# A change to a kernel

A Trainium2 kernel in raw Bass. Each change is traced through the code before it is run; then its result is given, and at the end why.

## The inputs

From the reference program:

~~~python
D_MODEL = 2048
BATCH = 1
SEQ = 256
DEPTH = 1
MEM_LEN = 256
MEM_HEADS = 4
MEM_HEAD_DIM = D_MODEL // MEM_HEADS
BLOCK_Q = 128
SB_HEADS = 8
SB_HEAD_DIM = D_MODEL // 16
SB_WIDTH = SB_HEADS * SB_HEAD_DIM
DIFF_HEADS = 8
DIFF_V_DIM = D_MODEL // 16
DIFF_QK_DIM = DIFF_V_DIM // 2
DIFF_Q_WIDTH = DIFF_HEADS * 2 * DIFF_QK_DIM
DIFF_WIDTH = DIFF_HEADS * DIFF_V_DIM
MIX_WIDTH = SB_WIDTH + DIFF_WIDTH
IN_SPLITS = (SB_WIDTH, SB_WIDTH, SB_WIDTH, DIFF_Q_WIDTH, DIFF_Q_WIDTH, DIFF_WIDTH)
IN_WIDTH = sum(IN_SPLITS)
ROPE_DIM = DIFF_QK_DIM // 4
ROPE_THETA = 500000.0
PEER_HEADS = 8
N_KEYS = 128
N_EXPERTS = N_KEYS * N_KEYS
PEER_TOPK = 16
PEER_QUERY_DIM = 256
PEER_HALF = PEER_QUERY_DIM // 2
PEER_TOKEN_BLOCK = 128
LN_EPS = 1e-5
RMS_EPS = 1e-6
DEEPNORM_ALPHA = (2 * DEPTH) ** 0.25
DEEPNORM_BETA = (8 * DEPTH) ** -0.25
kernel_name = "hybrid_stickbreak_diffattn_peer_deepnorm"
_drawn_inputs = setup_inputs
def setup_inputs(seed: int = 0) -> dict:
    key = jax.random.key(seed)
    ks = jax.random.split(key, 24)
    f32 = jnp.float32
    beta = DEEPNORM_BETA
    nrm = lambda k, shape: jax.random.normal(k, shape, dtype=f32)
    col_scale = jnp.concatenate([jnp.ones((2 * SB_WIDTH,), f32), beta * jnp.ones((SB_WIDTH,), f32),
                                 jnp.ones((2 * DIFF_Q_WIDTH,), f32), beta * jnp.ones((DIFF_WIDTH,), f32)])
    mkv_scale = jnp.concatenate([jnp.ones((D_MODEL,), f32), beta * jnp.ones((D_MODEL,), f32)])
    return {
        "x": nrm(ks[0], (BATCH, SEQ, D_MODEL)),
        "mem": nrm(ks[1], (BATCH, MEM_LEN, D_MODEL)),
        "w_in": nrm(ks[2], (DEPTH, D_MODEL, IN_WIDTH)) * (D_MODEL ** -0.5) * col_scale,
        "sb_norm_gain": 1.0 + 0.02 * nrm(ks[3], (DEPTH, SB_HEADS, SB_HEAD_DIM)),
        "df_lambda": 0.1 * nrm(ks[4], (DEPTH, 4, DIFF_QK_DIM)),
        "df_subln_gain": 1.0 + 0.02 * nrm(ks[5], (DEPTH, DIFF_V_DIM)),
        "w_o": nrm(ks[6], (DEPTH, MIX_WIDTH, D_MODEL)) * (MIX_WIDTH ** -0.5) * beta,
        "ln1_gain": 1.0 + 0.02 * nrm(ks[7], (DEPTH, D_MODEL)),
        "ln1_bias": 0.02 * nrm(ks[8], (DEPTH, D_MODEL)),
        "w_mq": nrm(ks[9], (DEPTH, D_MODEL, D_MODEL)) * (D_MODEL ** -0.5),
        "w_mkv": nrm(ks[10], (DEPTH, D_MODEL, 2 * D_MODEL)) * (D_MODEL ** -0.5) * mkv_scale,
        "w_mo": nrm(ks[11], (DEPTH, D_MODEL, D_MODEL)) * (D_MODEL ** -0.5) * beta,
        "ln2_gain": 1.0 + 0.02 * nrm(ks[12], (DEPTH, D_MODEL)),
        "ln2_bias": 0.02 * nrm(ks[13], (DEPTH, D_MODEL)),
        "w_pq": nrm(ks[14], (DEPTH, D_MODEL, PEER_HEADS * PEER_QUERY_DIM)) * (D_MODEL ** -0.5),
        "peer_sub_keys": nrm(ks[15], (DEPTH, 2, N_KEYS, PEER_HALF)) * (PEER_HALF ** -0.5),
        "peer_u": nrm(ks[16], (DEPTH, N_EXPERTS, D_MODEL)) * (D_MODEL ** -0.5),
        "peer_v": nrm(ks[17], (DEPTH, N_EXPERTS, D_MODEL)) * beta,
        "ln3_gain": 1.0 + 0.02 * nrm(ks[18], (DEPTH, D_MODEL)),
        "ln3_bias": 0.02 * nrm(ks[19], (DEPTH, D_MODEL)),
    }
def setup_inputs(seed=0):
    import zlib
    import numpy as np
    out = dict(_drawn_inputs(seed))
    spreads = {}
    factors = {'df_lambda': 3.234,
     'ln3_gain': 23.036,
     'ln3_bias': 23.541,
     'df_subln_gain': 2.676,
     'sb_norm_gain': 2.927}
    for name, (base, spread) in spreads.items():
        noise = np.random.default_rng([zlib.crc32(name.encode()), seed]).standard_normal(out[name].shape)
        drawn = base * np.exp(spread * noise) if base else spread * noise
        out[name] = __import__('jax').numpy.asarray(drawn.astype(out[name].dtype))
    for name, factor in factors.items():
        out[name] = (out[name] * factor).astype(out[name].dtype)
    return out
~~~

## The kernel

This version passes the check below. Parts that the changes do not touch are left out, as marked.

~~~python
import math
from collections import namedtuple
from contextlib import ExitStack
import concourse.bass as bass
from concourse import mybir
F32 = mybir.dt.float32
F32R = mybir.dt.float32r
U32 = mybir.dt.uint32
ALU = mybir.AluOpType
ACT = mybir.ActivationFunctionType
AX_X = mybir.AxisListType.X
P = 128
BANK = 512
# ... lines 14 to 21 left out
        self.eng, self.sem, self.base, self.n = eng, sem, 0, 0
# ... lines 23 to 33 left out
def layer_program(nc, x, mem, w_in, sb_gain, df_lambda, df_gain, w_o, ln1_g, ln1_b, w_mq, w_mkv,
                  w_mo, ln2_g, ln2_b, w_pq, sub_keys, peer_u, peer_v, ln3_g, ln3_b, rope, out):
    D = x.shape[2]
    NT = x.shape[1] // P
    T = NT * P
    KB = D // P
    SK = 2
    NS = KB // SK
    NP = D // BANK
# ... lines 43 to 50 left out
    MB = KB // MH
    SB_SCALE, DF_SCALE, M_SCALE = DH ** -0.5, QD ** -0.5, (D // MH) ** -0.5
    assert (P, T, KB, NP) == (DH, 2 * P, 16, 4) and NKEY == P and PH == SBH == 8
# ... lines 54 to 61 left out
    with ExitStack() as ctx:
        def sb(name, cols, dt=F32):
            return ctx.enter_context(nc.sbuf_tensor(name, [P, cols], dt))
        def sem(name):
            return ctx.enter_context(nc.semaphore(name))
        RC = NT * D
        RAW, SPLIT = 8, 4
        SC = SK * BANK
        base = -(-nc.sbuf_base // 32) * 32
        TEMPS = 5632
        MASKS = 3 * P + T
        arena = sb("arena", 7 * RC + (RAW + 2 * SPLIT) * SC + TEMPS + MASKS + SBW)
        def at(name, col, cols, dt=F32):
            return nc.alloc_sbuf_tensor_at(name, [P, cols], dt, offset=base + 4 * col)
        RING = (RAW + 2 * SPLIT) * SC
# ... lines 77 to 83 stand in the diff
        sbg = at("sb_gains", TA + TEMPS, SBW)
        masks = at("masks", TA + TEMPS + SBW, MASKS)
        before, neg_after, neg_ones = [masks[:, n * P:(n + 1) * P] for n in range(3)]
        causal = masks[:, 3 * P:3 * P + T]
        split_ring = at("split_ring", RAW * SC, 2 * SPLIT * SC, F32R)
        def blocks(r):
            return r[:, :].rearrange("p (k t) -> p k t", k=KB)
        def rows(r):
            return r[:, :].rearrange("p (t n) -> p t n", t=NT)
        def parts(hi, lo):
            return [[r[:, k * T:(k + 1) * T] for k in range(KB)] for r in (hi, lo)]
        def mixed_rest(k):
            kind, b, hh = k // SBH, k % SBH // 2, k % 2
# ... lines 97 to 106 stand in the diff
        df_qk = rows(r3)
        gain_b, bias_b = r4[:, 0:D], r4[:, D:2 * D]
        x_in, mkT, x2 = rows(r5), blocks(r5), rows(r5)
        mem_in, mv, key_scores = rows(r6), rows(r6), rows(r6)
        def slots(r, n, first=0):
            return [r[:, (first + s) * SC:(first + s + 1) * SC] for s in range(n)]
        raw, w_hi, w_lo = slots(ring, RAW), slots(split_ring, SPLIT), slots(split_ring, SPLIT, SPLIT)
        UW = KB // 2 * P
# ... lines 115 to 127 left out
        u_raw = [at(f"u_raw{s}", HOME[5] + s * UW, UW) for s in range(US)]
        u_t = [at(f"u_turned{s}", HOME[5] + (US + s) * UW, UW) for s in range(US)]
        u_lo = [at(f"u_lo{s}", HOME[5] + (US + s) * UW, UW, F32R) for s in range(US)]
        u_hi = [at(f"u_hi{s}", HOME[5] + (2 * US + s) * UW, UW, F32R) for s in range(US)]
        E = at("experts", 0, NKEY * ET)
# ... lines 133 to 136 left out
        r0_end, r1_end, r5_end = HOME[0] + RC, HOME[1] + RC, HOME[5] + RC
        v_raw = [at("v_raw0", HOME[0] + 2 * HALF, HALF), at("v_raw1", HOME[5] + HALF, HALF),
                 at("v_raw2", HOME[5], HALF), at("v_raw3", HOME[1] + 2 * HALF, HALF)]
        v_hi = [at("v_hi0", HOME[5] + 2 * HALF, HALF, F32R), at("v_hi1", HOME[3] + 2 * HALF, HALF, F32R)]
        v_lo = [at("v_lo0", TA + TEMPS + SBW // 2, HALF, F32R), at("v_lo1", HOME[3] + 3 * HALF, HALF, F32R)]
        e_pair = [at("e_pair0", TA + 4096, 2 * PAIR, F32R), at("e_pair1", r5_end - HALF, 2 * PAIR, F32R)]
        g_pair = [at(f"g_pair{s}", r0_end - HALF + s * PAIR, PAIR) for s in range(2)]
# ... lines 144 to 146 left out
        out_t = [[at("first_out_t0", r0_end - HALF, HALF), at("first_out_t1", r1_end - HALF, HALF)],
                 [at(f"second_out_t{n}", 5 * RC + n * HALF, HALF) for n in range(2)]]
        out_turned = at("out_turned", 2 * RC, 2 * HALF)
        dumped = at("dumped", 5 * RC + 2 * HALF, HALF)
        x2_back, y_out = rows(at("x2_back", 0, RC)), rows(at("y_out", RC, RC))
        ends = at("last_gain_bias", 2 * RC, 2 * D)
        gain3_b, bias3_b = ends[:, 0:D], ends[:, D:2 * D]
        lines = [r3[:, 0:D], ta[:, 0:D], ta[:, D:2 * D]]
        x2_lines = line_sum = r1[:, 0:D]
        held_hi, held_lo = [[at(f"held_{n}{j}", 3 * RC + (2 * j + m) * HALF, HALF, F32R) for j in range(HELD_V)]
# ... lines 157 to 217 left out
        ps = ctx.enter_context(nc.psum_tensor("ps", [P, 8, BANK], F32))
        def bank(b, n=1):
            return ps[:, b:b + n, :].rearrange("p b c -> p (b c)")
        x_landed = [sem(f"x_landed{q}") for q in range(NP)]
        mem_landed, small_landed = sem("mem_landed"), sem("small_landed")
        w_landed = [sem(f"w_landed{s}") for s in range(RAW)]
        hi_ready, lo_ready, w_used = sem("hi_ready"), sem("lo_ready"), sem("w_used")
        first_half_done = sem("first_half_done")
        pool_step, dve_step, act_step = sem("pool_step"), sem("dve_step"), sem("act_step")
# ... lines 227 to 232 stand in the diff
        e_ready, sp_ready = sem("e_ready"), sem("sp_ready")
        s_ready, stick_ready = sem("s_ready"), sem("stick_ready")
        smax_ready, p_ready, wexp_in, wexp_out = sem("smax_ready"), sem("p_ready"), sem("wexp_in"), sem("wexp_out")
        w_ready, pw_ready = sem("w_ready"), sem("pw_ready")
        o_ready, pT_ready, pT_copied = sem("o_ready"), sem("pT_ready"), sem("pT_copied")
        ss_ready, ms_ready, rms_ready, o_normed = sem("ss_ready"), sem("ms_ready"), sem("rms_ready"), sem("o_normed")
        do_ready, oT_ready, oT_hi, oT_copied = sem("do_ready"), sem("oT_ready"), sem("oT_hi"), sem("oT_copied")
# ... lines 240 to 267 left out
        PS = 2 * NS
        IN_PAIRS = w_in.shape[2] // (2 * BANK)
        MKV0 = IN_PAIRS
        WO0 = MKV0 + w_mkv.shape[2] // (2 * BANK)
# ... lines 272 to 275 left out
        CREDIT = 2
        HELD = 3
        QUERY_LOADS = PQ0 * (PS // RAW)
        block = ctx.enter_context(nc.Block())
        @block.sync
        def _(sp):
            def load_x(qs):
                for q in qs:
                    cols = slice(q * BANK, (q + 1) * BANK)
                    sp.dma_start(x_in[:, :, cols], x_rows[:, :, cols]).then_inc(x_landed[q], 16)
            def load_pair(w, i, pair, first=False):
                for j in range(PS):
                    if not (first and j < RAW):
                        sp.wait_ge(lo_ready, pair * PS + (j + 1 - RAW))
                    cols = w[0][:, bass.ds(i * 2 * BANK + (j // NS) * BANK, BANK)]
                    src = cols.rearrange("(s k p) n -> s p k n", s=NS, p=P)[j % NS]
                    dst = raw[j % RAW].rearrange("p (k n) -> p k n", k=SK)
# ... lines 293 to 298 left out
            with sp.Fori(1, IN_PAIRS) as i:
                load_pair(w_in, i, i)
            for w, first_pair in ((w_mkv, MKV0), (w_o, WO0), (w_mq, MQ0), (w_mo, MO0)):
                with sp.Fori(0, w.shape[2] // (2 * BANK)) as i:
                    load_pair(w, i, i + first_pair)
            def load_query_weights(pair, js):
                rows_of = w_pq[0].rearrange("(m q k s) n -> m q s k n", m=2, q=4, k=KB // 2)
                for j in js:
                    sp.wait_ge(lo_ready, (PQ0 + pair) * PS + (j + 1 - RAW))
                    m, k = j % NS // 4, SK * (j % 4)
                    cols = slice((2 * pair + j // NS) * BANK, (2 * pair + j // NS + 1) * BANK)
                    for q in range(4):
                        dst = raw[j % RAW][32 * q:32 * q + 32, :].rearrange("p (k n) -> p k n", k=SK)
                        sp.dma_start(dst, rows_of[m][q][:, k:k + SK, cols]).then_inc(w_landed[j % RAW], 16)
# ... lines 313 to 317 left out
            load_query_weights(0, range(12, PS))
            load_query_weights(1, range(PS))
# ... lines 320 to 333 left out
            with sp.Fori(0, (UNITS - 8) // 6 - 0) as n:
# ... lines 335 to 368 left out
            with sp.Fori(1, PASS_PAIRS // 2 - 1) as i:
# ... lines 370 to 373 left out
            with sp.Fori(0, PASS_PAIRS // 2) as i:
# ... lines 375 to 377 left out
            for n, (t, first, end) in enumerate(stores):
                cols = slice(first * BANK, end * BANK)
# ... lines 380 to 383 left out
        def _(pe):
# ... lines 385 to 392 left out
            def part_products(kind, w, parts_of, nth, b0, opens=False, closes=False):
                for k in range(SK):
                    kk = nth * SK + k
                    first, last = kk == 0 and opens, kk == KB - 1 and closes
                    for nb in range(NT if kind == "rows" else 4):
                        for n, a in enumerate(parts_of):
                            if kind == "rows":
                                m = nc.tensor.matmul(ps[:, b0 + nb, :], a[kk][:, nb * P:(nb + 1) * P],
                                                     w[:, k * BANK:(k + 1) * BANK], start=first and n == 0, stop=last)
                            else:
                                m = nc.tensor.matmul(ps[:, b0 + nb // 2, (nb % 2) * T:(nb % 2 + 1) * T],
                                                     w[:, k * BANK + nb * P:k * BANK + (nb + 1) * P], a[kk],
                                                     start=first and nb % 2 == 0 and n == 0, stop=last and nb % 2 == 1,
                                                     skip_group_check=True)
                return m
            def slices(kind, js, pair, acts, par, spare):
                b0 = 2 * par
                for j in js:
                    if j % NS == 0:
                        pe.wait_ge(proj_taken, pair * 2 + j // NS + CREDIT - spare)
                    pe.wait_ge(hi_ready, pair * PS + j + 1)
                    part_products(kind, w_hi[j % SPLIT], acts, j % NS, b0, opens=True)
# ... lines 415 to 420 stand in the diff
                slices("rows", range(NS, PS - 2), pair, acts, 1 ^ flip, 1)
                for j in ends:
                    pe.wait_ge(lo_ready, pair * PS + j + 1)
                for t in range(NT):
                    for j in ends:
                        hi, lo = w_hi[j % SPLIT], w_lo[j % SPLIT]
                        for k in range(SK):
                            kk = j % NS * SK + k
                            a_hi, a_lo = acts[0][kk], acts[1][kk]
                            for n, (a, w) in enumerate(((a_hi, hi), (a_hi, lo), (a_lo, hi))):
                                m = nc.tensor.matmul(ps[:, b0 + t, :], a[:, t * P:(t + 1) * P],
                                                     w[:, k * BANK:(k + 1) * BANK], start=False,
                                                     stop=kk == KB - 1 and n == 2)
                        if t == NT - 1:
                            m.then_inc(w_used, 1)
                    if t == 0:
                        m.then_inc(first_half_done, 1)
            def panel(kind, s, pair, acts, flip=0):
                slices(kind, range(s * NS, (s + 1) * NS), pair, acts, s ^ flip, 1)
            def section(kind, first_pair, pairs, acts, flip=0):
                with pe.Fori(first_pair, first_pair + pairs) as pair:
                    for s in range(2):
                        panel(kind, s, pair, acts, flip)
            def rest_of_pair(pair, acts):
                slices("cols", range(4, NS), pair, acts, 0, 1)
                panel("cols", 1, pair, acts)
# ... lines 447 to 449 left out
            pe.wait_ge(idle_tile_set, 1)
            keep_clock(7, r1, 5, 256)
            pe.wait_ge(consts_ready, 1)
            def turn_x(q):
                pe.wait_ge(x_landed[q], 16)
                for g in (2 * q, 2 * q + 1):
                    turn(x_in, g, g)
            turn_x(0)
# ... lines 458 to 468 stand in the diff
            for j in range(NS):
                slices("rows", [NS + j], IN_PAIRS - 1, xT, 0, 1)
                if j > 0:
                    turn(mem_in, j - 1, 8 + j - 1)
            turn(mem_in, 7, 15)
            def attention_body(b, kind):
                pair = b + MKV0
                pe.wait_ge(k_staged, b + 1)
                pe.wait_ge(oT_copied, b * 2 - 1 + CREDIT)
                pe.wait_ge(proj_taken, 2 * MKV0 - 1 + CREDIT)
                for hh in range(2):
                    q0 = (b * 2 + hh) * T
                    nc.tensor.matmul(ps[:, 2 + hh, 0:T], k_st[:, hh * T:hh * T + P], r1[:, bass.ds(q0, T)],
                                     start=True, stop=True)
                    nc.tensor.matmul(ps[:, 2 + hh, T:ZC], k_st[:, hh * T + P:(hh + 1) * T], r1[:, bass.ds(q0 + P, P)],
                                     start=True, stop=True).then_inc(z_ready, 1)
                pe.wait_ge(df_staged, b + 1)
                pe.wait_ge(pT_copied, b * 2 + CREDIT)
# ... lines 487 to 494 left out
                slices(kind, range(0, 4), pair, memT, 0, 0)
                pe.wait_ge(dfT_copied, b * 2 + 2)
                pe.wait_ge(o_normed, b * 2 + CREDIT)
                pe.wait_ge(oT_copied, b * 2 + CREDIT)
# ... lines 499 to 509 left out
                for hh in range(2):
                    pe.wait_ge(sp_ready, b * 2 + hh + 1)
                    nc.tensor.matmul(ps[:, 2 + hh, 0:ZC], neg_after[:, :], sp_z[hh], start=True, stop=False,
                                     skip_group_check=True)
                    nc.tensor.matmul(ps[:, 2 + hh, P:T], neg_ones[:, :], sp_z[hh][:, T:ZC], start=False, stop=True,
                                     skip_group_check=True).then_inc(stick_ready, 1)
                slices(kind, range(4, 8), pair, memT, 0, 0)
# ... lines 517 to 531 left out
                slices(kind, range(8, 12), pair, memT, 0, 0)
                for hh in range(2):
                    pe.wait_ge(pT_copied, b * 2 + hh + 1 + CREDIT)
# ... lines 535 to 542 left out
                pe.wait_ge(o_normed, b * 2 + 1 + CREDIT)
# ... lines 544 to 546 left out
                slices(kind, range(12, 15), pair, memT, 0, 0)
                pe.wait_ge(o_normed, b * 2 + 2 + CREDIT)
# ... lines 549 to 551 left out
                slices(kind, range(15, 16), pair, memT, 0, 0)
            with pe.Fori(0, BODIES // 2) as b:
                attention_body(b, "cols")
            with pe.Fori(BODIES // 2, BODIES) as b:
                attention_body(b, "rows")
            pe.wait_ge(oT_copied, 2 * BODIES + CREDIT)
            section("rows", WO0, NP // 2 - 1, mixedT, flip=1)
            panel("rows", 0, WO0 + NP // 2 - 1, mixedT, flip=1)
            last_panel(WO0 + NP // 2 - 1, mixedT, 1)
            keep_clock(7, p1, 14, BANK)
            def turn_norm(src, nth, done, pair, acts):
# ... lines 563 to 566 left out
                for g in range(8):
                    if g == 0:
                        turn_group(1)
                    if g == 0:
                        pe.wait_ge(proj_taken, pair * 2 - 1 + CREDIT)
                    pe.wait_ge(turned_hi, nth + g + 1)
                    pe.wait_ge(hi_ready, pair * PS + g + 1)
                    part_products("cols", w_hi[g % SPLIT], acts[:1], g, 0, opens=True)
                    pe.wait_ge(lo_ready, pair * PS + g + 1)
                    part_products("cols", w_lo[g % SPLIT], acts[:1], g, 0)
                    pe.wait_ge(turned_taken, nth + g + 1)
                    m = part_products("cols", w_hi[g % SPLIT], acts[1:], g, 0, closes=True)
                    m.then_inc(w_used, 1)
# ... lines 580 to 582 left out
            panel("cols", 1, MQ0, x1T)
            section("cols", MQ0 + 1, NP // 2 - 1, x1T)
            def cross_scores(h):
                pe.wait_ge(proj_taken, 2 * MO0 - int(h < MH - 1) + CREDIT)
# ... lines 587 to 591 left out
            def turn_shares(h):
                pe.wait_ge(cn_ready, h + 1)
                if h == 0:
                    pe.wait_ge(proj_taken, 2 * MO0 - 1 + CREDIT)
# ... lines 596 to 617 left out
            for g in range(KB // 2):
# ... lines 619 to 638 left out
            def key_products(pair, s):
                pe.wait_ge(proj_taken, pair * 2 + s + 1 + CREDIT)
                pe.wait_ge(ks_copied, pair * 2 + s - 2 * PQ0 + CREDIT - 1)
# ... lines 642 to 654 left out
            def split_unit(i, h, slot, b):
                def half_sums(u, halves, done):
                    for k in range(KB // 2):
                        kk = h * (KB // 2) + k
# ... lines 659 to 687 left out
            def hi_tile(slot, e, b, tile, start=False):
                return nc.tensor.matmul(ps[:, tile, 0:PAIR], v_hi[slot][:, tile * P:(tile + 1) * P],
                                        e_pair[e][:, b * PAIR:(b + 1) * PAIR], start=start, stop=False,
                                        skip_group_check=True)
            def lo_tile(slot, e, b, tile):
                return nc.tensor.matmul(ps[:, tile, 0:ET], v_lo[slot][:, tile * P:(tile + 1) * P],
                                        e_pair[e][:, b * PAIR:b * PAIR + ET], start=False, stop=False,
                                        skip_group_check=True)
# ... lines 696 to 741 left out
            with pe.Fori(1, PASS_PAIRS // 2 - 1) as i:
# ... lines 743 to 751 left out
            with pe.Fori(PASS_PAIRS // 2 + 1, PAIRS // 2 - 2) as i:
# ... lines 753 to 758 left out
            def held_products(t, q, j, start):
                e_at = slice(t * P, (t + 1) * P)
                hi, lo = [r[j][:, q * BANK:(q + 1) * BANK] for r in (held_hi, held_lo)]
                for n, (e, v) in enumerate(((held_e_hi, hi), (held_e_hi, lo), (held_e_lo, hi))):
                    nc.tensor.matmul(ps[:, 2 * t + q, :], e[:, j, e_at], v, start=start and n == 0, stop=False,
                                     skip_group_check=True)
            def add_turned(t, q):
                for k in range(4):
                    tile = out_t[1][q][:, k * OUT_T + t * P:k * OUT_T + (t + 1) * P]
                    m = nc.tensor.matmul(ps[:, 2 * t + q, k * P:(k + 1) * P], tile, ident[:, :], start=False, stop=False,
                                         skip_group_check=True)
# ... lines 770 to 785 left out
        def _(act):
            steps = Steps(act, act_step)
            act.sem_inc(proj_taken, CREDIT)
            act.sem_inc(ks_copied, CREDIT)
            act.sem_inc(oT_copied, CREDIT)
            act.sem_inc(gelu_ready, HELD)
            act.sem_inc(pT_copied, CREDIT)
            def copy_turned(dst, nth, groups):
                for g in groups:
                    act.wait_ge(turned, nth + g + 1)
                    nc.scalar.activation(dst[:, g * 2 * T:(g + 1) * 2 * T], ps[:, 4 + (nth + g) % 4, :],
                                         ACT.Copy).then_inc(turned_hi, 1)
            def copy_turned_norm(nth, pair):
                for g in range(8):
                    act.wait_ge(turned, nth + g + 1)
                    nc.scalar.activation(p1[:, g * 2 * T:(g + 1) * 2 * T], ps[:, 4 + g % 4, :], ACT.Copy)\
# ... lines 802 to 804 left out
            def split_hi(pair, js, start=False):
                for j in js:
                    nth = pair * (PS // RAW) + j // RAW + 1
# ... lines 808 to 811 left out
                    if not start:
                        act.wait_ge(w_used, pair * PS + (j + 1 - SPLIT))
                    nc.scalar.activation(w_hi[j % SPLIT], raw[j % RAW], ACT.Copy).then_inc(hi_ready, 1)
            def take(kind, dst, col, pair, s, b0):
                act.wait_ge(w_used, pair * PS + (s + 1) * NS)
                if kind == "rows":
                    nc.scalar.activation(dst[:, :, bass.ds(col, BANK)], ps[:, b0:b0 + 2, :],
                                         ACT.Copy).then_inc(proj_taken, 1)
                else:
                    nc.scalar.activation(dst[:, bass.ds(col, 2 * BANK)], bank(b0, 2), ACT.Copy).then_inc(proj_taken, 1)
# ... lines 822 to 826 left out
            def section(kind, dst, first_pair, pairs, width=BANK):
                with act.Fori(0, pairs) as i:
                    split_pair(i + first_pair,
                               lambda s: take(kind, dst, (i * 2 + s) * width, i + first_pair, s, 2 - 2 * s))
            copy_turned(p0, 0, range(2))
            split_hi(0, range(2), start=True)
            copy_turned(p0, 0, range(2, 4))
            split_hi(0, range(2, 4), start=True)
            split_hi(0, [4])
            copy_turned(p0, 0, range(4, 6))
            split_hi(0, range(5, 7))
            copy_turned(p0, 0, range(6, 8))
            split_hi(0, [7])
            act.dma_start(rope_cs[:, :].rearrange("p (t c) -> p t c", t=NT),
                          rope.rearrange("(t p) c -> p t c", p=P)).then_inc(small_landed, 16)
            act.dma_start(lam_in, df_lambda[0].rearrange("a d -> (a d)").partition_broadcast(P)).then_inc(small_landed, 16)
            act.dma_start(sbg[:, :], sb_gain[0].rearrange("h d -> (h d)").partition_broadcast(P)).then_inc(small_landed, 16)
            act.dma_start(dfg[:, :], df_gain[0].partition_broadcast(P)).then_inc(small_landed, 16)
            for pair in range(2):
                if pair == 1:
                    act.wait_ge(roped, 1)
# ... lines 848 to 854 stand in the diff
            last = IN_PAIRS - 1
            split_hi(last, range(4, 11))
            take("rows", df_v, 0, last, 0, 2)
            split_hi(last, range(11, 14))
            for g in range(6):
                copy_turned(p0, 8, [g])
                if g < 5:
                    split_hi(last, [14 + g])
            copy_turned(p0, 8, [6])
            take("rows", df_v, BANK, last, 1, 0)
            copy_turned(p0, 8, [7])
            split_hi(last, [19])
            def attention_body(b, kind):
                for hh in range(2):
                    act.wait_ge(dfT_ready, b * 2 + hh + 1)
                    nc.scalar.activation(dfT[hh], ps[:, 4 + hh, :], ACT.Copy).then_inc(dfT_copied, 1)
                pair = b + MKV0
                for hh in range(2):
                    act.wait_ge(z_ready, b * 2 + hh + 1)
                    for dst, src, func, scale in ((e_z[hh], ps[:, 2 + hh, 0:ZC], ACT.Copy, SB_SCALE),
# ... lines 875 to 892 left out
                dst, width = (r5, 2 * BANK) if kind == "cols" else (mv, BANK)
                i = b if kind == "cols" else b - BODIES // 2
                split_hi(pair, range(8, 11))
                take(kind, dst, i * 2 * width, pair, 0, 0)
# ... lines 897 to 902 left out
                for hh in range(2):
                    act.wait_ge(pT_ready, b * 2 + hh + 1)
                    nc.scalar.activation(pT[hh], ps[:, 4 + hh, 0:ZC], ACT.Copy).then_inc(pT_copied, 1)
# ... lines 906 to 912 left out
                nc.scalar.activation(p1[:, bass.ds(b * 2 * T, 2 * T)], ps[:, 2, :], ACT.Copy).then_inc(oT_hi, 1)
                split_hi(pair, range(16, 19))
                act.wait_ge(oT_ready, b * 2 + 2)
                nc.scalar.activation(p1[:, bass.ds(b * 2 * T + SBH * T, 2 * T)], ps[:, 7, :],
                                     ACT.Copy).then_inc(oT_hi, 1)
                take(kind, dst, i * 2 * width + width, pair, 1, 0)
                split_hi(pair, [19])
            act.preload_act_table_set("natural_log_exp_and_others")
            for first, kind in ((0, "cols"), (BODIES // 2, "rows")):
                with act.Fori(first, first + BODIES // 2) as b:
# ... lines 923 to 925 left out
            with act.Fori(WO0, WO0 + NP // 2) as pair:
                split_pair(pair)
            copy_turned_norm(16, MQ0)
            for i in range(NP // 2):
                split_pair(i + MQ0, lambda s: take("cols", r0, (i * 2 + s) * 2 * BANK, i + MQ0, s, 2 * s),
# ... lines 931 to 938 left out
            def copy_shares(h):
                act.wait_ge(cT_ready, h + 1)
                nc.scalar.activation(c_pT[:, h, :, :], ps[:, h, :].rearrange("p (m q) -> p m q", m=NT),
                                     ACT.Copy).then_inc(cT_copied, 1)
# ... lines 943 to 948 left out
            for g in range(KB // 2):
                act.wait_ge(co_ready, g + 1)
                nc.scalar.activation(p1[:, g * 2 * T:(g + 1) * 2 * T], ps[:, 4 + g % 4, :], ACT.Copy)\
# ... lines 952 to 955 left out
            nc.scalar.activation(keysT[:, :], ps[:, 7, 0:2 * NKEY], ACT.Copy).then_inc(keysT_copied, 1)
            copy_turned_norm(24, PQ0)
            def copy_scores(n, tk, panels=NP):
                act.wait_ge(ks_copied, panels + CREDIT)
                nc.scalar.activation(tk.sc, r6[:, bass.ds(n * 2 * NKEY, 2 * NKEY)], ACT.Copy).then_inc(sc_ready, 1)
            def gate_exps(n, tk):
                act.wait_ge(top_ready, n + 1)
                nc.scalar.activation(tk.ntop, tk.top[:, 0:1], ACT.Copy, scale=-1.0).then_inc(ntop_ready, 1)
                act.wait_ge(ntop_ready, n + 1)
                nc.scalar.activation(tk.top, tk.top, ACT.Exp, bias=tk.ntop, accum_out=tk.gsum).then_inc(gexp_ready, 1)
            def gate_shares(n, tk):
                act.wait_ge(gexp_ready, n + 1)
                act.wait_ge(gsum_ready, n + 1)
                nc.scalar.activation(gate_all[:, bass.ds(n * TOPK, TOPK)], tk.top, ACT.Copy, scale=tk.gsum).then_inc(gate_ready, 1)
            def unit_hi(u, slot):
                act.wait_ge(u_turned, u + 1)
                nc.scalar.activation(u_hi[slot][:, :], u_t[slot][:, :], ACT.Copy).then_inc(u_hi_ready, 1)
            for i in range(NP // 2):
                def take_scores(s):
                    act.wait_ge(ks_ready, i * 2 + s + 1)
                    nc.scalar.activation(key_scores[:, :, bass.ds((i * 2 + s) * BANK, BANK)],
                                         ps[:, 4 + 2 * s:6 + 2 * s, :], ACT.Copy).then_inc(ks_copied, 1)
                def take_queries(s):
                    act.wait_ge(w_used, (PQ0 + i) * PS + (s + 1) * NS)
                    if s == 0:
                        act.wait_ge(ks_copied, i * 2 + CREDIT)
                    nc.scalar.activation(pq_st[s].rearrange("p b t -> p (b t)"), bank(2 * s, 2),
                                         ACT.Copy).then_inc(proj_taken, 1)
# ... lines 984 to 1036 left out
            def expert_parts(col, pair, scaled=None):
                if scaled is not None:
                    act.wait_ge(e_scaled, scaled)
                nc.scalar.activation(e_hi[pair % 2], by_block(E[:, bass.ds(col, PAIR)]), ACT.Copy).then_inc(e_hi_ready, 1)
            def v_part(n, landed, slot, used=None):
# ... lines 1042 to 1044 left out
                nc.scalar.activation(v_hi[n % 2][:, :], v_raw[slot][:, :], ACT.Copy).then_inc(v_hi_ready, 1)
# ... lines 1046 to 1053 left out
            def copy_tiles(h, tiles):
                for tile in tiles:
# ... lines 1056 to 1060 left out
                    nc.scalar.activation(dst, ps[:, tile, ET:PAIR], ACT.Copy).then_inc(tile_copied, 1)
# ... lines 1062 to 1089 left out
            def held_expert_parts(p):
                first = (PASS_PAIRS - HELD_V // 2 + p) * PAIR
                nc.scalar.activation(held_e_hi[:, 2 * p:2 * p + 2, 0:ET],
                                     E[:, first:first + PAIR].rearrange("p (b t) -> p b t", b=2),
                                     ACT.Copy).then_inc(e_hi_ready, 1)
            def held_v_part(j):
                act.wait_ge(v_landed[j], HALVES // 4 * 16)
                nc.scalar.activation(held_hi[j][:, :], v_raw[j][:, :], ACT.Copy).then_inc(v_hi_ready, 1)
# ... lines 1098 to 1109 left out
            nc.scalar.activation(dumped[:, :], y_out[:, 0, 0:HALF], ACT.Copy, accum_out=row_sums[:, 0:1]).then_inc(sum_done, 1)
# ... lines 1111 to 1119 left out
        def _(pool):
            steps = Steps(pool, pool_step)
            pool.sem_inc(o_normed, CREDIT)
# ... lines 1123 to 1145 left out
            for n in range(P * T // ZW):
                pool.wait_ge(w_used, 5 * n + 4)
# ... lines 1148 to 1156 left out
            def stage(b):
                nc.gpsimd.tensor_copy(k_st, r1[:, bass.ds(b * 2 * T + SBH * T, 2 * T)]).then_inc(k_staged, 1)
# ... lines 1159 to 1166 left out
            pool.wait_ge(proj_taken, 2 * MKV0 - 2 + CREDIT)
            pool.wait_ge(roped, 3)
            stage(0)
            with pool.Fori(0, BODIES - 1) as b:
                attention_body(b)
            powers(BODIES - 1)
            pool.wait_ge(w_used, WO0 * PS)
# ... lines 1174 to 1197 left out
            for n in range(NT * PH):
# ... lines 1199 to 1203 left out
                for j in range(n * TOPK, (n + 1) * TOPK):
                    pool.indirect_dma_start(gates_by_one, bass.IndirectOffsetOnAxis(ap=idx_all[:, j:j + 1], axis=0),
                                            gate_all[:, j:j + 1], None, compute_op=ALU.add).then_inc(g_added, 16)
# ... lines 1207 to 1253 left out
            for n, rows_left in enumerate((64, 32, 16)):
                if n:
                    pool.wait_ge(line_folded, 16 * n)
                pool.dma_start(line_sum[0:rows_left, :], line_sum[rows_left:2 * rows_left, :], accum_op=ALU.add)\
# ... lines 1258 to 1263 left out
            pool.dma_start(x2_back[P - PICKED:P, 1, :], line_sum[0:PICKED, :], accum_op=ALU.add).then_inc(line_folded, 16)
# ... lines 1265 to 1268 left out
        def _(dve):
# ... lines 1270 to 1279 left out
            def split_lo(pair, js):
                for j in js:
                    dve.wait_ge(hi_ready, pair * PS + j + 1)
                    nc.vector.tensor_tensor(w_lo[j % SPLIT], raw[j % RAW], w_hi[j % SPLIT].bitcast(F32),
                                            ALU.subtract).then_inc(lo_ready, 1)
            nc.vector.memset(r1[:, 0:P + 256], 0.0).then_inc(idle_tile_set, 1)
            turned_lo((p0, p4), 0, range(2))
            split_lo(0, range(2))
            turned_lo((p0, p4), 0, range(2, 4))
            split_lo(0, range(2, 5))
            turned_lo((p0, p4), 0, range(4, 6))
# ... lines 1291 to 1297 stand in the diff
                                                  lam_in[:, (2 * n + 1) * QD:(2 * n + 2) * QD], ALU.mult))
                steps.wait()
                steps.did(nc.vector.tensor_reduce(lam_s[:, n:n + 1], lam_pr, AX_X, ALU.add))
# ... lines 1301 to 1311 stand in the diff
            heads = 2 * SBW // QD
            both = ta[:, 0:heads * ROT].rearrange("p (h c) -> p h c", h=heads)
            cross = ta[:, heads * ROT:2 * heads * ROT].rearrange("p (h c) -> p h c", h=heads)
            for t in range(NT):
                part = df_qk[:, t].rearrange("p (h c) -> p h c", c=QD)[:, :, 0:ROT]
                cos_t = cos2[:, t:t + 1, :].to_broadcast([P, heads, ROT])
                sin_t = sin2[:, t:t + 1, :].to_broadcast([P, heads, ROT])
                steps.did(nc.vector.tensor_tensor(both, part, cos_t, ALU.mult))
# ... lines 1320 to 1322 left out
                steps.did(nc.vector.tensor_tensor(part, both, cross, ALU.add))
                steps.wait()
            dve.sem_inc(roped, 1)
            split_lo(IN_PAIRS - 1, range(8, 14))
            for g in range(8):
                turned_lo((p0, p4), 8, [g])
                if g < 5:
                    split_lo(IN_PAIRS - 1, [14 + g])
            split_lo(IN_PAIRS - 1, [19])
            diag_of = lambda a: a.rearrange("p (b c) -> p b c", b=3)[:, 0:3:2, :]
            before2 = before[:, :].unsqueeze(1).to_broadcast([P, 2, P])
            def rms_norm(b, nth, src_bank, sums, root, gain_of, dst):
                dve.wait_ge(ss_ready, nth)
                nc.vector.tensor_scalar(sums, sums, 1.0 / DH, RMS_EPS, ALU.mult, ALU.add).then_inc(ms_ready, 1)
# ... lines 1337 to 1342 left out
            def attention_body(b):
                pair = b + MKV0
                for hh in range(2):
                    dve.wait_ge(e_ready, b * 2 + hh + 1)
                    chain(nc.vector.scalar_tensor_tensor(out=sp_z[hh], in0=e_z[hh], scalar=0.0, in1=sp_z[hh],
                                                         op0=ALU.max, op1=ALU.add))
# ... lines 1349 to 1351 left out
                    split_lo(pair, (4 + 2 * hh, 5 + 2 * hh))
                dve.wait_ge(s_ready, b + 1)
                for st in range(2):
                    steps.did(nc.vector.tensor_tensor(s_t0[:, st:4:2, :], ps[:, 6 + st, 0:T].rearrange("p (h c) -> p h c", h=2),
                                                      causal[:, P:T].unsqueeze(1).to_broadcast([P, 2, P]), ALU.add))
                for hh in range(2):
                    steps.did(nc.vector.tensor_tensor(s_t1[hh], ps[:, 4:6, hh * T:(hh + 1) * T],
                                                      causal[:, :].unsqueeze(1).to_broadcast([P, 2, T]), ALU.add))
# ... lines 1360 to 1365 left out
                for hh in range(2):
                    dve.wait_ge(stick_ready, b * 2 + hh + 1)
                    nc.vector.tensor_tensor(e_z[hh], e_z[hh], ps[:, 2 + hh, 0:ZC], ALU.add).then_inc(wexp_in, 1)
# ... lines 1369 to 1375 left out
                for hh in range(2):
                    p2 = (s_t0[:, 2 * hh + 1, :], s_t1[hh][:, 1, :])
                    p1 = (s_t0[:, 2 * hh, :], s_t1[hh][:, 0, :])
# ... lines 1379 to 1382 left out
                    for n in range(2):
                        c = 4 * n + 2 * hh
                        m = nc.vector.scalar_tensor_tensor(out=p1[n], in0=p1[n], scalar=rsum[:, c:c + 1], in1=p2[n],
                                                           op0=ALU.mult, op1=ALU.add)
                    m.then_inc(pw_ready, 1)
                split_lo(pair, range(8, 12))
                rms_norm(b, b * 2 + 1, 7, ss, rs, lambda hh: sbg[:, bass.ds((b * 2 + hh) * DH, DH)], sb_n)
                split_lo(pair, range(12, 16))
                rms_norm(b, b * 2 + 2, 6, dss, drs, lambda hh: dfg[:, :], df_n)
                mixed_rests(b, 0, 2)
                split_lo(pair, range(16, 19))
                mixed_rests(b, 1, 7)
                split_lo(pair, [19])
            def mixed_rests(b, kind, src_bank):
                dve.wait_ge(oT_hi, b * 2 + kind + 1)
                nc.vector.tensor_tensor(mixed_lo[:, kind, :, bass.ds(b * T, T)],
                                        ps[:, src_bank, :].rearrange("p (h t) -> p h t", h=2),
                                        p1[:, bass.ds(b * 2 * T + kind * SBH * T, 2 * T)].bitcast(F32)
                                        .rearrange("p (h t) -> p h t", h=2), ALU.subtract).then_inc(oT_copied, 1)
            with dve.Fori(0, BODIES) as b:
# ... lines 1403 to 1405 left out
            def residual(z, x_old, first_pair):
                for q in range(NP):
                    pair, s = first_pair + q // 2, q % 2
                    cols = slice(q * BANK, (q + 1) * BANK)
                    split_lo(pair, range(4 + 8 * s, 11 + 8 * s - int(q == NP - 1)))
                    if q == NP - 1:
                        dve.wait_ge(first_half_done, 1 + int(first_pair == MO0))
                        steps.did(nc.vector.scalar_tensor_tensor(out=z[:, 0, cols], in0=x_old[:, 0, cols], scalar=ALPHA,
                                                                 in1=ps[:, 2 - 2 * s, :], op0=ALU.mult, op1=ALU.add))
                        steps.wait()
                        steps.did(nc.vector.bn_stats(stats[:, 0, q, :], z[:, 0, cols]))
                        dve.wait_ge(w_used, pair * PS + (s + 1) * NS)
                        nc.vector.scalar_tensor_tensor(out=z[:, 1, cols], in0=x_old[:, 1, cols], scalar=ALPHA,
                                                       in1=ps[:, 3 - 2 * s, :], op0=ALU.mult, op1=ALU.add).then_inc(proj_taken, 1)
                        dve.wait_ge(proj_taken, q + (2 * first_pair + 1 + CREDIT))
                        steps.did(nc.vector.bn_stats(stats[:, 1, q, :], z[:, 1, cols]))
                        continue
                    dve.wait_ge(w_used, pair * PS + (s + 1) * NS)
                    for t in range(NT):
                        m = nc.vector.scalar_tensor_tensor(out=z[:, t, cols], in0=x_old[:, t, cols], scalar=ALPHA,
                                                           in1=ps[:, 2 - 2 * s + t, :], op0=ALU.mult, op1=ALU.add)
                        if t == NT - 1:
                            m.then_inc(proj_taken, 1)
                        else:
                            steps.did(m)
                    if q < NP - 1:
                        split_lo(pair, [11 + 8 * s])
                    steps.wait()
                    for t in range(NT):
                        if t == NT - 1:
                            dve.wait_ge(proj_taken, q + (2 * first_pair + 1 + CREDIT))
                        steps.did(nc.vector.bn_stats(stats[:, t, q, :], z[:, t, cols]))
            def norm(z, dst, nth, turned_before, pair):
# ... lines 1439 to 1442 left out
                nc.vector.tensor_scalar(veps, mvar[:, :, 1], LN_EPS, None, ALU.add).then_inc(var_ready, 1)
# ... lines 1444 to 1505 left out
            def turn_unit(u, slot, nth, held=True):
# ... lines 1507 to 1509 left out
                nc.vector.transpose(u_t[slot][:, :].rearrange("p (k c r) -> p c k r", k=KB // 2, c=4),
                                    u_raw[slot][:, :].rearrange("p (c k s) -> p c k s", c=4, k=KB // 2)).then_inc(u_turned, 1)
# ... lines 1512 to 1515 left out
            def search(n, tk, gap):
# ... lines 1517 to 1569 left out
                nc.vector.tensor_scalar(idx_all[:, bass.ds(n * TOPK, TOPK)], tk.idxf, float(T), token[:, bass.ds(n, 1)],
                                        ALU.mult, ALU.add).then_inc(idx_ready, 1)
# ... lines 1572 to 1634 left out
            def take_tiles(h, tiles):
                for tile in tiles:
                    dve.wait_ge(tile_copied, h * 8 + tile + 1)
                    dst = out_t[h][tile // 4][:, tile % 4 * OUT_T:tile % 4 * OUT_T + ET]
                    nc.vector.tensor_tensor(dst, dst, ps[:, tile, 0:ET], ALU.add).then_inc(tile_taken, 1)
# ... lines 1640 to 1671 left out
            def line_work(n):
# ... lines 1673 to 1675 left out
                if n == DOTS_AT:
                    dve.wait_ge(line_used, LINES // 2)
                    nc.vector.tensor_reduce(line_dot, line_half.rearrange("p (c q) -> p c q", q=2), AX_X,
                                            ALU.add).then_inc(line_used, 1)
# ... lines 1680 to 1752 left out
            def scaled(t, src, ends):
                for c in ends:
                    nc.vector.scalar_tensor_tensor(out=y_out[:, t, c], in0=src[:, c], scalar=rstd[:, t:t + 1],
                                                   in1=bias3_b[:, c], op0=ALU.mult, op1=ALU.add).then_inc(y_ready, 1)
# ... lines 1757 to 1768 left out
            nc.vector.tensor_scalar(veps[:, 0:1], square_sum, 1.0 / D, LN_EPS, ALU.mult, ALU.add).then_inc(var_ready, 1)
# ... lines 1770 to 1775 left out
            nc.vector.tensor_scalar(veps[:, 1:2], mvar[:, 1, 1:2], LN_EPS, None, ALU.add).then_inc(var_ready, 1)
# ... lines 1777 to 1805 left out
~~~

## The check

Each version is built for the chip and then run in the instruction-level simulator with its race detector on. The run must end, and the outputs must be finite and agree with the reference within bounds. A version can fail by a data race, a semaphore race, a deadlock, NaN or inf, wrong values, a read of memory that it has not written, or a refusal by the build. The simulator fills memory that was never written with NaN and refuses most reads of bytes that still belong to an earlier tile. The race detector takes semaphore waits and drains, with what follows from them, as order. Queue order serves between TensorE's matmuls and transposes, except in the row-tile case below; on another engine it does not order a compute instruction's write after an earlier compute instruction's read, whatever the distance. It also counts as data races, when nothing orders them, two engines on one PSUM bank and 32-partition quadrant, reads included; two matmuls from different row tiles of one tiling mode into one bank and quadrant; and two Pool instructions in which different Q7 cores both read or both write the same 16 partitions, the cores being counted from each operand's start partition. A wait on an engine's compute instruction covers its earlier compute instructions. Most reads of SBUF or PSUM bytes last written under another tensor's name are refused, padding included.

## Change 1, to the kernel above

~~~diff
--- before.py
+++ after.py
@@ -77,7 +77,9 @@
         HOME = {n: RING + s * RC for s, n in enumerate((2, 4, 6, 0, 1, 3, 5))}
         TA = RING + 7 * RC
         r0, r1, r2, r3, r4, r5, r6 = [at(f"region{n}", HOME[n], RC) for n in range(7)]
-        p0, p1, p3, p4 = [at(f"parts{n}", HOME[n], RC, F32R) for n in (0, 1, 3, 4)]
+        p1, p3 = [at(f"parts{n}", HOME[n], RC, F32R) for n in (1, 3)]
+        p4_to_0 = at("parts4_to_0", HOME[4], HOME[0] + RC - HOME[4], F32R)[:, :]
+        p4, p0 = p4_to_0[:, 0:RC], p4_to_0[:, 2 * RC:3 * RC]
         ring = at("weight_ring", 0, RING)
         ta = at("temps", TA, TEMPS)
         ta_parts = at("temp_parts", TA, TEMPS, F32R)
@@ -97,10 +99,13 @@
             c = kind * D + hh * SBW + b * T
             return p3[:, c:c + T]
         xT = memT = parts(p0, p4)
+        x_lo_hi = p4_to_0.rearrange("p (m n) -> p m n", m=3)[:, 0:3:2, :]
         mixedT = [parts(p1, p3)[0], [mixed_rest(k) for k in range(KB)]]
         x1T = coT = x2T = parts(p1, p3)
         mixed_lo = p3[:, :].rearrange("p (m h n) -> p m h n", m=2, h=2)
         cqT = blocks(r0)
+        def qk_tiles(n):
+            return r1[:, n * 4 * T:(n + 1) * 4 * T].rearrange("p (b t) -> p b t", b=4)
         sb_v, df_v = rows(r2)[:, :, 0:SBW], rows(r2)[:, :, SBW:D]
         z1 = rows(r0)
         x1 = rows(r2)
@@ -227,6 +232,7 @@
         consts_ready = sem("consts_ready")
         turned, turned_hi, turned_taken = sem("turned"), sem("turned_hi"), sem("turned_taken")
         proj_taken = sem("proj_taken")
+        qk_copied = sem("qk_copied")
         roped = sem("roped")
         k_staged, df_staged = sem("k_staged"), sem("df_staged")
         z_ready, dfT_ready, dfT_copied = sem("z_ready"), sem("dfT_ready"), sem("dfT_copied")
@@ -415,6 +421,26 @@
                     pe.wait_ge(lo_ready, pair * PS + j + 1)
                     m = part_products(kind, w_lo[j % SPLIT], acts[:1], j % NS, b0, closes=True)
                     m.then_inc(w_used, 1)
+            def joined_slices(js, pair, b0):
+                for j in js:
+                    if j % NS == 0:
+                        pe.wait_ge(proj_taken, pair * 2 + j // NS + CREDIT - 1)
+                    pe.wait_ge(hi_ready, pair * PS + j + 1)
+                    for k in range(SK):
+                        kk = j % NS * SK + k
+                        for nb in range(4):
+                            nc.tensor.matmul(ps[:, b0 + nb, :].rearrange("p (m t) -> p m t", m=2),
+                                             w_hi[j % SPLIT][:, k * BANK + nb * P:k * BANK + (nb + 1) * P],
+                                             x_lo_hi[:, :, kk * T:(kk + 1) * T], start=kk == 0, stop=False,
+                                             skip_group_check=True)
+                    pe.wait_ge(lo_ready, pair * PS + j + 1)
+                    for k in range(SK):
+                        kk = j % NS * SK + k
+                        for nb in range(4):
+                            m = nc.tensor.matmul(ps[:, b0 + nb, T:2 * T],
+                                                 w_lo[j % SPLIT][:, k * BANK + nb * P:k * BANK + (nb + 1) * P],
+                                                 xT[0][kk], start=False, stop=kk == KB - 1, skip_group_check=True)
+                    m.then_inc(w_used, 1)
             def last_panel(pair, acts, flip):
                 b0 = 2 * (1 ^ flip)
                 ends = (PS - 2, PS - 1)
@@ -458,11 +484,12 @@
             keep_clock(7, r1, 2, 256)
             for j in range(NS):
                 pe.wait_ge(turned_taken, j + 1)
-                slices("cols", [j], 0, xT, 1, 1)
+                joined_slices([j], 0, 0)
                 if j in (0, 2, 4):
                     turn_x(j // 2 + 1)
-            panel("cols", 1, 0, xT, flip=1)
-            section("cols", 1, 1, xT, flip=1)
+            joined_slices(range(NS, PS), 0, 4)
+            for s in range(2):
+                joined_slices(range(s * NS, (s + 1) * NS), 1, 4 * s)
             section("rows", 2, IN_PAIRS - 3, xT, flip=1)
             panel("rows", 0, IN_PAIRS - 1, xT, flip=1)
             pe.wait_ge(mem_landed, 16)
@@ -848,7 +875,8 @@
                     nc.scalar.activation(lam_e, lam_s, ACT.Exp).then_inc(roped, 1)
                 for s in range(2):
                     split_hi(pair, range(4 + 8 * s if pair + s else 8, 11 + 8 * s))
-                    take("cols", r1, (2 * pair + s) * 2 * BANK, pair, s, 2 - 2 * s)
+                    act.wait_ge(w_used, pair * PS + (s + 1) * NS)
+                    nc.scalar.activation(qk_tiles(2 * pair + s), ps[:, 4 * s:4 * s + 4, 0:T], ACT.Copy).then_inc(qk_copied, 1)
                     split_hi(pair, [11 + 8 * s])
             section("rows", sb_v, 2, 1)
             section("rows", df_qk, 3, 2)
@@ -1291,7 +1319,13 @@
             split_lo(0, range(5, 7))
             turned_lo((p0, p4), 0, range(6, 8))
             split_lo(0, [7])
-            split_lo(0, range(8, 15))
+            def add_qk(n):
+                dve.wait_ge(qk_copied, n + 1)
+                nc.vector.tensor_tensor(qk_tiles(n), qk_tiles(n), ps[:, 4 * (n % 2):4 * (n % 2) + 4, T:2 * T],
+                                        ALU.add).then_inc(proj_taken, 1)
+            split_lo(0, range(8, 11))
+            add_qk(0)
+            split_lo(0, range(11, 15))
             dve.wait_ge(small_landed, 64)
             for n in range(2):
                 steps.did(nc.vector.tensor_tensor(lam_pr, lam_in[:, 2 * n * QD:(2 * n + 1) * QD],
@@ -1301,11 +1335,18 @@
                 steps.wait()
             dve.sem_inc(roped, 1)
             steps.did(nc.vector.tensor_scalar(dfg[:, :], dfg[:, :], 1.0 - LAMBDA_INIT, None, ALU.mult))
-            split_lo(0, range(15, 20))
+            split_lo(0, range(15, 19))
+            add_qk(1)
+            split_lo(0, [19])
             dve.wait_ge(roped, 2)
             chain(nc.vector.tensor_tensor(neg_lam, lam_e[:, 1:2], lam_e[:, 0:1], ALU.subtract))
             steps.did(nc.vector.tensor_scalar(neg_lam, neg_lam, -LAMBDA_INIT, None, ALU.add))
-            with dve.Fori(1, IN_PAIRS - 1) as pair:
+            split_lo(1, range(4, 11))
+            add_qk(2)
+            split_lo(1, range(11, 19))
+            add_qk(3)
+            split_lo(1, [19])
+            with dve.Fori(2, IN_PAIRS - 1) as pair:
                 split_lo(pair, range(4, 20))
             split_lo(IN_PAIRS - 1, range(4, 8))
             dve.wait_ge(proj_taken, 10 + CREDIT)
~~~

### Trace

**Step 1. The hunks, in order.**
- Names: `p0` and `p4` stop being tensors `parts0` and `parts4` and become slices of one F32R tensor `parts4_to_0`.
- Views: `x_lo_hi` picks blocks 0 and 2 of that tensor. `qk_tiles(n)` views 4·T columns of `r1`.
- Semaphore: `qk_copied` is new.
- PE: `joined_slices` uses four banks from `b0`.
- PE calls: pair 0 half 0 goes to banks 0-3 and half 1 to banks 4-7; pair 1 goes to `4 * s`.
- ACT: `take("cols", r1, ...)` becomes a wait on `w_used` and a copy of columns 0:T of four banks, with `qk_copied` incremented.
- DVE: `add_qk(n)` adds columns T:2T and increments `proj_taken`; the `split_lo` calls are cut around it, and the Fori starts at 2.

**Step 2. Do the views name the right bytes?** `HOME` enumerates (2, 4, 6, 0, 1, 3, 5), so region 4 is at RING+RC, region 6 at RING+2RC and region 0 at RING+3RC. The length `HOME[0] + RC - HOME[4]` is 3RC. Block 0 is region 4 (`p4`, low part), block 1 is region 6, and block 2 is region 0 (`p0`, high part). `0:3:2` gives [lo, hi]. `copy_turned(p0, ...)` and `turned_lo((p0, p4), ...)` write through slices of the same tensor, so the bytes are read under the name that wrote them. `parts(p0, p4)` only slices, which a view allows.

**Step 3. Does the moving operand touch region 6, where `mem` lands?** The pattern is a partition step, then [2·RC, 2], then [1, T]. With RC = 4096 the middle step is 8192 elements, below the 32768 at which the Trainium skill's SBUF page reports a code-generation failure. It stays inside the 12288-column row. Region 6 is skipped element by element. Would a detector that takes only the outer span object? The passing code loads `x_in[:, :, cols]` quarter by quarter while earlier quarters are being turned; the outer spans of those accesses overlap too (quarter 1 spans 512 to 3072, quarter 0 owns 2048 to 2560). So exact patterns are being compared.

**Step 4. Is the matmul legal and its sum right?** The stationary is 128 columns of `w_hi`, the moving is 2·256 = 512, and the output is one 2 KiB bank. Columns 0:T receive w_hi·x_lo; columns T:2T receive w_hi·x_hi. The second loop adds w_lo·x_hi to T:2T. These are the same three products as before. `start=kk == 0` occurs once per bank, on the first full-width matmul, because each `nb` has its own bank; no second start clears it. At j=0 the low product has `start=False` and accumulates on set bits. Columns 0:T never see `stop`, but `stop` has no effect on the data and `skip_group_check=True` is set. The stick-breaking pair in the passing code also closes only part of its bank.

**Step 5. Are banks 4-7 free when pair 0 half 1 begins?** `copy_turned` reads `ps[:, 4 + (nth + g) % 4, :]`. The first loop ends with `pe.wait_ge(turned_taken, 8)`, before slice 7, so all eight groups have been taken when `joined_slices(range(NS, PS), 0, 4)` starts. That `turned_taken` follows the ACT copy rests on the body of `turned_lo`, which is left out; the earlier kernel relied on it in the same role, since `xT` group j was read after it. The turns issued inside the loop use banks 4-7 while the slices use 0-3. `keep_clock(7, ...)` is issued on PE before.

**Step 6. `proj_taken`, by number.** ACT starts it at 2.
- Pair 0: the waits are 1 and 2, met at once; the two halves are on fresh banks.
- Pair 1 half 0, banks 0-3: the wait is 3, which needs `add_qk(0)`.
- Pair 1 half 1, banks 4-7: the wait is 4, which needs `add_qk(1)`.
- Pair 2 rows half 0, flip 1, banks 2-3: the wait is 5, `add_qk(2)`, which emptied banks 0-3. `add_qk(3)` may still be reading 4-7; these are different banks.
- Pair 2 half 1, banks 0-1: the wait is 6.

The mem turns into banks 4-7 follow a wait of 12. The DVE wait `10 + CREDIT` equals 2+4+2+4 = 12. Pool's `2 * MKV0 - 2 + CREDIT` is also 12.

**Step 7. Can an ACT increment stand in for a DVE one?** ACT's first `take`, pair 2 half 0, could raise the count to 6 while `add_qk(3)` is pending. It waits for `w_used` 40. PE's slice j=3 of pair 2 needs `lo_ready` 36, and the 36th increment is `split_lo(1, [19])`, issued after `add_qk(3)`. The check states that a wait on an engine's compute instruction covers its earlier compute instructions. So `add_qk(3)` precedes every ACT take, and no wait has two possible sources. ACT's initial `sem_inc` precedes `qk_copied`, hence `add_qk(0)`.

**Step 8. Deadlock: DVE now stops inside the split sequence.**
- `add_qk(0)`: lo is at 11. ACT has issued hi 8..10 (j=10 needs `w_used` 7), then waits `w_used` 8, which needs lo 8. Met. Hi 11 comes after the copy, and DVE asks for it only after `add_qk(0)`.
- `add_qk(1)`: lo is at 19. DVE needs hi 19; ACT issues `range(12, 19)`, the last needing `w_used` 15, hence lo 15, which stands before the lambda work. ACT then waits `w_used` 16, which needs lo 16. Met.
- `small_landed` 64: its DMAs were issued by ACT before this loop.
- `roped`: DVE adds 1 before lo 15; ACT at pair 1 waits 1 and adds the second after the Exp; DVE waits 2 after `split_lo(0, [19])`.
- Pair 1: hi 4..10, then `w_used` 24 with lo at 27; then hi 11..18, `w_used` 32 with lo at 35. PE's wait of 4 is met by `add_qk(1)`.
- Loads: slice 18 needs lo 11. Met.

The splits cover pair 0's 0..19 and pair 1's 4..19; the Fori resumes at 2, so the count is unbroken.

**Step 9. The two new instructions and r1.** ACT reads [128, 4, 256] of PSUM in fp32 after `w_used`, into `r1` under its own name. DVE has one PSUM and one SBUF input, which the skill's PSUM page allows, and writes in place at identical addresses after `qk_copied`. ACT's and DVE's reads of one bank are thus ordered. Column order is unchanged: tile nb lands at n·1024 + nb·256, as `bank(b0, 2)` gave. The zeros that `keep_clock` reads from `r1` are overwritten only after `w_used` 8, later on the PE queue than those reads. Later readers, Pool's `stage` at 12 and PE's scores at 13, wait behind all four adds.

**Step 10. Weighing.** No fault was found. The riskiest new access is the ACT/DVE/PE sharing of banks 4-7 between turning, pair 0 half 1 and pair 1 half 1; `pe.wait_ge(turned_taken, j + 1)` at j=7 and the `proj_taken` wait of 4 close it. The residual doubt is the mixed-engine count of `proj_taken`, closed by `split_lo(1, [19])` standing after `add_qk(3)`. The forecast is a pass.

Verdict before the run: it passes the check (chance of passing: 87 in 100).

### Result

The version passed the check. It also gave the right result on a Trainium2 chip.

## Why change 1 passed

A near version read memory that it had not written, or went out of bounds:

~~~text
RuntimeError: Attempt to read data for sbuf tensor parts4_to_0_66 (id: 24) accessed memory that's potentially conflicting with
  - parts0_56 (line 75, 
~~~

From that version to this one:

~~~diff
--- before.py
+++ after.py
@@ -78,5 +78,7 @@
         TA = RING + 7 * RC
         r0, r1, r2, r3, r4, r5, r6 = [at(f"region{n}", HOME[n], RC) for n in range(7)]
-        p0, p1, p3, p4 = [at(f"parts{n}", HOME[n], RC, F32R) for n in (0, 1, 3, 4)]
+        p1, p3 = [at(f"parts{n}", HOME[n], RC, F32R) for n in (1, 3)]
+        p4_to_0 = at("parts4_to_0", HOME[4], HOME[0] + RC - HOME[4], F32R)[:, :]
+        p4, p0 = p4_to_0[:, 0:RC], p4_to_0[:, 2 * RC:3 * RC]
         ring = at("weight_ring", 0, RING)
         ta = at("temps", TA, TEMPS)
@@ -98,5 +100,5 @@
             return p3[:, c:c + T]
         xT = memT = parts(p0, p4)
-        x_lo_hi = at("parts4_to_0", HOME[4], 3 * RC, F32R)[:, :].rearrange("p (m n) -> p m n", m=3)[:, 0:3:2, :]
+        x_lo_hi = p4_to_0.rearrange("p (m n) -> p m n", m=3)[:, 0:3:2, :]
         mixedT = [parts(p1, p3)[0], [mixed_rest(k) for k in range(KB)]]
         x1T = coT = x2T = parts(p1, p3)
~~~

The joined matmul reads the low and high parts of `x` through a single operand, `x_lo_hi`, so those bytes must carry the name under which they were written.

Here `p4, p0 = p4_to_0[:, 0:RC], p4_to_0[:, 2 * RC:3 * RC]` makes both parts slices of the one tensor `parts4_to_0`. `copy_turned(p0, ...)` and `turned_lo((p0, p4), ...)` therefore write under the name the matmul reads. The `0:3:2` step leaves out the middle block, region 6, where `mem` lands under its own name.

The near version kept `p0` and `p4` as tensors `parts0` and `parts4`, and opened a second tensor over the same addresses only for `x_lo_hi`. Its message refuses a read of `parts4_to_0` as conflicting with `parts0`; the printed list is cut there, and `parts4` is likely another entry. The deciding rule comes from the check: most reads of bytes last written under another tensor's name are refused, this matmul's among them. The addresses were the same in both versions; the near version on a chip is not run.

The bank sharing holds by `turned_taken` reaching 8 before `joined_slices(range(NS, PS), 0, 4)`, and by each `add_qk` raising `proj_taken`: pair 1 waits for 3 and 4, pair 2 for 5 and 6.

The trace in hindsight. The forecast was right. Step 2 decided it: the parts are written through slices of the tensor that is read, which is exactly where the near version failed.

Step 6 is false in "the two halves are on fresh banks": half 1 of pair 0 uses banks 4-7, which held the turned groups; step 5's `turned_taken` wait of 8 frees them. The other counts hold on recount: `lo_ready` 36 is 20 + 16, and 12 is 2 + 4 + 2 + 4. Step 8's "DVE adds 1 before lo 15" is true only of slice 15, counted from 0: as a count of `lo_ready`, which is how the same step uses "lo 15" just above, the increment of `roped` stands after 15 and before 16, and no wait depends on the difference.

Step 5 rested on the left-out body of `turned_lo`, as it said. Step 3 inferred exact pattern comparison from the passing code. The pass settles both for the simulator, along with the mixed ACT and DVE increments of `proj_taken` in step 7.

To carry over. When a change reads two existing buffers through one wider view, check that their writers go through slices of that same tensor and not through other names at the same addresses. Check also that the view's step leaves out whatever lies between them.
